# A change to a kernel

A Trainium2 kernel in raw Bass. Each change is traced through the code before it is run; then its result is given, and at the end why.

## The inputs

From the reference program:

~~~python
D_MODEL = 1024
BATCH = 1
SEQ = 2048
DEPTH = 2
MIX_WIDTH = D_MODEL
POOL_WINDOWS = (2, 4, 8, 16)
POOL_WIDTH = MIX_WIDTH // 2
POOL_GROUP = POOL_WIDTH // len(POOL_WINDOWS)
HGRN_WIDTH = MIX_WIDTH - POOL_WIDTH
HGRN_EXPAND = 128
HGRN_HEADS = HGRN_WIDTH // HGRN_EXPAND
HGRN_HEAD_I = HGRN_WIDTH // HGRN_HEADS
HGRN_FDIM = HGRN_HEADS * HGRN_EXPAND
HGRN_CHUNK = 64
EVEN_IN = POOL_WIDTH + 2 * HGRN_FDIM + HGRN_WIDTH + MIX_WIDTH
RWKV_HEAD = 64
RWKV_HEADS = MIX_WIDTH // RWKV_HEAD
DECAY_LORA = 64
ICL_LORA = 64
VALUE_LORA = 32
N_EVEN = (DEPTH + 1) // 2
N_ODD = DEPTH // 2
NORM_EPS = 1e-6
LNX_EPS = 64e-5
F32 = jnp.float32
kernel_name = "hybrid_pool_hgrn2_rwkv7_adaln"
_drawn_inputs = setup_inputs
def setup_inputs(seed: int = 0) -> dict:
    key = jax.random.key(seed)
    ks = iter(jax.random.split(key, 32))
    def nrm(shape, scale):
        return scale * jax.random.normal(next(ks), shape, F32)
    D, W = D_MODEL, MIX_WIDTH
    return {
        "x": nrm((BATCH, SEQ, D), 1.0),
        "c": nrm((BATCH, D), 1.0),
        "ada_w": nrm((DEPTH, D, 3 * D), D ** -0.5),
        "ada_b": nrm((DEPTH, 3 * D), 0.01),
        "pre_g": 1.0 + nrm((DEPTH, D), 0.05),
        "post_g": 1.0 + nrm((DEPTH, D), 0.05),
        "ev_w_in": nrm((N_EVEN, D, EVEN_IN), D ** -0.5),
        "ev_w_out": nrm((N_EVEN, W, D), W ** -0.5),
        "pool_w": nrm((N_EVEN, len(POOL_WINDOWS), POOL_GROUP, POOL_GROUP), POOL_GROUP ** -0.5),
        "pool_scale": 1.0 + nrm((N_EVEN, POOL_WIDTH), 0.1),
        "hgrn_lb_logits": nrm((N_EVEN, HGRN_FDIM), 0.5),
        "hgrn_onorm_g": 1.0 + nrm((N_EVEN, HGRN_WIDTH), 0.05),
        "rw_mu": jax.random.uniform(next(ks), (N_ODD, 6, D), F32),
        "rw_w_rkvz": nrm((N_ODD, 4, D, W), D ** -0.5),
        "rw_w0": jax.random.uniform(next(ks), (N_ODD, W), F32, -5.0, 0.0),
        "rw_w1": nrm((N_ODD, D, DECAY_LORA), D ** -0.5),
        "rw_w2": nrm((N_ODD, DECAY_LORA, W), 0.1 * DECAY_LORA ** -0.5),
        "rw_a0": nrm((N_ODD, W), 0.1),
        "rw_a1": nrm((N_ODD, D, ICL_LORA), D ** -0.5),
        "rw_a2": nrm((N_ODD, ICL_LORA, W), 0.1 * ICL_LORA ** -0.5),
        "rw_k_k": 0.85 + nrm((N_ODD, W), 0.05),
        "rw_k_a": 1.0 + nrm((N_ODD, W), 0.05),
        "rw_r_k": nrm((N_ODD, RWKV_HEADS, RWKV_HEAD), 0.1),
        "rw_lnx_g": 1.0 + nrm((N_ODD, W), 0.05),
        "rw_lnx_b": nrm((N_ODD, W), 0.01),
        "rw_w_out": nrm((N_ODD, W, D), W ** -0.5),
        "rw_v0": nrm((N_ODD - 1, W), 0.1),
        "rw_v1": nrm((N_ODD - 1, D, VALUE_LORA), D ** -0.5),
        "rw_v2": nrm((N_ODD - 1, VALUE_LORA, W), 0.1 * VALUE_LORA ** -0.5),
    }
def setup_inputs(seed=0):
    import zlib
    import numpy as np
    out = dict(_drawn_inputs(seed))
    spreads = {}
    factors = {'ada_b': 2.941,
     'rw_w1': 7.691,
     'rw_w2': 8.0,
     'rw_a0': 2.972,
     'rw_lnx_g': 3.032,
     'rw_lnx_b': 8.0}
    for name, (base, spread) in spreads.items():
        noise = np.random.default_rng([zlib.crc32(name.encode()), seed]).standard_normal(out[name].shape)
        drawn = base * np.exp(spread * noise) if base else spread * noise
        out[name] = jnp.asarray(drawn.astype(out[name].dtype))
    for name, factor in factors.items():
        out[name] = (out[name] * factor).astype(out[name].dtype)
    return out
~~~

## The kernel

This version passes the check below. Parts that the changes do not touch are left out, as marked.

~~~python
from contextlib import ExitStack
import concourse.bass as bass
import concourse.mybir as mybir
from concourse.alu_op_type import AluOpType as ALU
ACT = mybir.ActivationFunctionType
F32 = mybir.dt.float32
I32 = mybir.dt.int32
U8 = mybir.dt.uint8
ds = bass.ds
P = 128
D = 1024
KC = D // P
SEQ = 2048
TB = 512
JT = TB // P
HG = 4
RP = 8
NP = 6
HC = 128
LEVELS = 7
# ... lines 21 to 36 stand in the diff
BANKM = [("lo", 0), ("rk", 0)] + [x for v in range(SEQ // TB * RP)
                                  for x in [("bk", v)] + ([("rk", v + 1)] if v + 1 < SEQ // TB * RP else [])
                                  + ([("lo", (v + 3) // RP)] if (v + 3) % RP == 0 and v + 3 < SEQ // TB * RP else [])] \
    + [("var", SEQ // TB * RP - 1)]
def turn(order, what, v):
    return order.index((what, v))
# ... lines 43 to 59 left out
NU = NB * RP
LORA_SLOT = 0
OUT1_ORDER = [2, 0, 1, 3, 4, 5, 6, 7]
def slot_uses():
    uses = [[x for b in range(NB) for x in ([("hg", b, g) for g in range(HG)] if s < NP else []) + [("o0", b)]]
            for s in range(SLOTS)]
    for v in range(NU):
        b, p = v // RP, v % RP
        if p == 0:
            uses[0].append(("lo", b))
        for i, m in enumerate("krvz"):
            uses[i].append((m, v))
        for i, last in ((0, 2), (1, 2), (2, 1), (3, 1)):
            if b and p == last:
                uses[i].append(("o", b - 1))
    for i in range(4):
        uses[i].append(("o", NB - 1))
# ... lines 77 to 89 left out
    def wait(self, n=None):
# ... lines 91 to 96 left out
def build(nc, io, n_blocks=SEQ // TB):
    ctx = ExitStack()
    with ctx:
        def sb(name, shape, dt=F32):
            return ctx.enter_context(nc.sbuf_tensor(name, shape, dt))
        bank = [ctx.enter_context(nc.psum_tensor(f"bank{i}", [P, 512], F32)) for i in range(8)]
        MS, XB, UZ, YB = bank[4], bank[5], bank[6], bank[7]
        OB = bank[5]
        LV = [bank[6], bank[7]]
        IV = [bank[2], bank[3]]
# ... lines 107 to 120 left out
        ident64 = sb("ident64", [P, 64])
        cent64 = sb("cent64", [P, 64])
        umask = sb("umask", [P, 32], U8)
        r_Q = sb("r_Q", [P, 2, NCH * 64])
        ident = sb("ident", [P, 128])
# ... lines 126 to 142 left out
        h_uf, h_uq, h_vT, h_ugp, h_ugh = ([hview(TB) for _ in range(2)] for _ in range(5))
        h_U = [hview(16 + TB) for _ in range(2)]
        h_sq, h_sgp, h_e1, h_en, h_l2, h_k, h_cum = (hview(TB) for _ in range(7))
        h_D = [hview(TB) for _ in range(2)]
        h_Z = [hview(TB) for _ in range(2)]
        h_sc, h_ec, h_kd, h_kdT, h_pp, h_sqo, h_rn = (hview(TB) for _ in range(7))
# ... lines 149 to 175 left out
        r_AR = [rview(1024) for _ in range(2)]
        r_BK, r_BKt = rview(1024), rview(1024)
        r_Gs = [rview(2048) for _ in range(2)]
        r_VT = rview(TB)
        r_U, r_xs, r_pm = rview(64), rview(64), rview(64)
        xy_at = rpos[0]
        r_X = rview(TB)
        r_Y = [rview(TB) for _ in range(2)]
        r_bv = [rview(TB) for _ in range(2)]
        r_y, r_yd = rview(TB), rview(TB)
        r_z = [rview(TB) for _ in range(2)]
        r_sw, r_cs, r_av, r_k, r_v, r_r, r_ta, r_tb, r_km = (rview(TB) for _ in range(9))
        r_zs = r_pv = r_tb
        r_kn = r_k
        r_ec = [rview(NCH) for _ in range(2)]
# ... lines 191 to 203 left out
        m_ge = wring[:, 4, 512:640]
        m_le = wring[:, 4, 640:768]
        names = """su_rows su_post su_iota su_tr su_param su_csig su_cond su_lbe su_acc su_accd su_mm
        su_done passed own_dve own_act own_pool r_load h1 h1_save n_std n_xn n_tr n_ev_act n_ev_dve w2_in pw_in
        pw_free hp_ready hp_ev h_sig h_gate h_sp h_en h_enc h_l2 h_lsu h_k h_cum h_ec h_dif h_e h_z h_lv h_lvc h_dk h_ek
# ... lines 209 to 215 stand in the diff
        x_pre = [ctx.enter_context(nc.semaphore(f"x_pre{j}")) for j in range(JT)]
        x_out = [ctx.enter_context(nc.semaphore(f"x_out{j}")) for j in range(JT)]
        r_save = [ctx.enter_context(nc.semaphore(f"r_save{j}")) for j in range(JT)]
        w_in = [ctx.enter_context(nc.semaphore(f"w_in{s}")) for s in range(SLOTS)]
        w_used = [ctx.enter_context(nc.semaphore(f"w_used{s}")) for s in range(SLOTS)]
# ... lines 221 to 238 left out
        def gs_at(c, h):
            return ((2 * (c // 4) + h) * 4 + c % 4) * P
        def first(t, m):
            return t.rearrange("p (a x m) -> p a x m", x=2, m=m)[:, :, 0, :]
        def second(t, m):
            return t.rearrange("p (a x m) -> p a x m", x=2, m=m)[:, :, 1, :]
        def packed(t, m):
            return t.rearrange("p (a m) -> p a m", m=m)
        def half_of(h):
            return slice(64 * h, 64 * h + 64)
        @block.sync
        def _(sp):
            n_rows = 0
            for src, at, dst in (
# ... lines 253 to 263 left out
                sp.dma_start(dst[at:at + src.shape[0], :], src).then_inc(S["su_rows"], 16)
                n_rows += 1
            assert n_rows == 14
            for i in range(2 * KC):
# ... lines 268 to 270 left out
                if i % KC == 0:
                    if i:
                        sp.wait_ge(S["su_accd"], 1)
                    sp.dma_start(postb[i // KC], io["post_g"][i // KC:i // KC + 1, :].to_broadcast([P, D])).then_inc(S["su_post"], 16)
                    sp.dma_start(gpost[i // KC], io["ada_b"][i // KC:i // KC + 1, 2 * D:3 * D].to_broadcast([P, D])).then_inc(S["su_post"], 16)
# ... lines 276 to 388 left out
        def _(pe):
            pe.wait_ge(S["su_iota"], 6)
            pe.wait_ge(S["su_rows"], 14 * 16)
            pe.transpose(MS[:, 0:N_A], rowsA[0:N_A, :], ident[0:N_A, 0:N_A]).then_inc(S["su_tr"], 1)
            pe.transpose(XB[:, 0:N_B], rowsB[0:N_B, :], ident[0:N_B, 0:N_B]).then_inc(S["su_tr"], 1)
# ... lines 394 to 434 left out
            def hgrn_mix(b, g):
# ... lines 436 to 451 left out
                for n in range(LEVELS + 1):
# ... lines 453 to 456 left out
                    for c in range(JT):
                        cc = slice(c * HC, (c + 1) * HC)
# ... lines 459 to 465 left out
                pe.matmul(MS[:, :], poolw[:, :], h_pp, start=True, stop=True).then_inc(S["h_po"], 1)
# ... lines 467 to 469 left out
                for c in range(JT):
                    cc = slice(c * HC, (c + 1) * HC)
# ... lines 472 to 477 left out
                for c in range(JT):
                    cc = slice(c * HC, (c + 1) * HC)
# ... lines 480 to 486 left out
                    pe.matmul(MS[:, 0:HC], h_kdT[:, cc], h_vT[q][:, cc], start=True, stop=True).then_inc(S["h_sz"], 1)
# ... lines 488 to 490 left out
                pe.matmul(MS[:, :], ones[:, :], h_sqo, start=True, stop=True).then_inc(S["h_ss"], 1)
# ... lines 492 to 499 left out
            def out_proj(b, l, early=True):
                if l == 0:
                    pe.wait_ge(S["h_y"], 1 + (b + 1) * HG)
                else:
                    pe.wait_ge(S["r_done"], 1 + (b + 1) * RP)
# ... lines 505 to 523 left out
            def lora_down(B):
# ... lines 525 to 527 left out
                pe.wait_ge(S["ms_free"], turn(BANKM, "lo", B))
                w = wring[:, LORA_SLOT, :].rearrange("p (k e) -> p k e", k=KC)
                for k in range(KC):
                    pe.matmul(MS[0:64, :], w[:, k, 0:64], xmv[2][:, k, :], start=(k == 0), stop=(k == KC - 1))
                    mm = pe.matmul(MS[64:128, :], w[:, k, 64:128], xmv[3][:, k, :], start=(k == 0), stop=(k == KC - 1))
                mm.then_inc(S["ms_ready"], 1)
            def project(v, m, n0, n1):
                w = wring[:, m, :].rearrange("p (k e) -> p k e", k=KC)
                for k in range(n0, n1):
                    if k == 0:
                        if m == PROJ_Z:
                            pe.wait_ge(S["b1_free"], turn(BANK1, "z", v))
                        else:
                            pe.wait_ge(S["b0_free"], turn(BANK0, "krv"[m], v))
                        pe.wait_ge(w_in[m], (use(m, "krvz"[m], v) + 1) * 16)
                    if v % RP == 0:
                        pe.wait_ge(S["mx"], mix_at(v // RP, MIX_K + m) + k + 1)
                    mm = pe.matmul(bank[1 if m == PROJ_Z else 0][:, :], w[:, k, :], xmv[MIX_OF[m]][:, k, :],
                                   start=(k == 0), stop=(k == KC - 1))
                if n1 == KC:
                    mm.then_inc(S["b1_ready"] if m == PROJ_Z else S["b0_ready"], 1)
            def lora_up(v, i):
# ... lines 550 to 552 left out
                pe.wait_ge(S["b1_free"], turn(BANK1, "wa"[i], v))
                r = half_of(i)
                pe.matmul(bank[1][:, :], w2a2[r, v % 2, :], lora[r, :], start=True, stop=True).then_inc(S["b1_ready"], 1)
            def key_sum(v):
                pe.wait_ge(S["r_ksq"], v + 1)
                pe.wait_ge(S["b1_free"], turn(BANK1, "ks", v))
                pe.matmul(bank[1][:, :], blk[:, :], r_ta, start=True, stop=True).then_inc(S["b1_ready"], 1)
            def bonus_sum(v):
                pe.wait_ge(S["r_rk"], v + 1)
                pe.wait_ge(S["ms_free"], turn(BANKM, "rk", v))
                pe.matmul(MS[:, :], blk[:, :], r_ta, start=True, stop=True).then_inc(S["ms_ready"], 1)
            def variance(v):
                pe.wait_ge(S["y_sb"], v + 1)
                if v == NU - 1:
                    pe.wait_ge(S["ms_free"], turn(BANKM, "var", v))
                    pe.matmul(MS[:, :], blk[:, :], r_yd, start=True, stop=True).then_inc(S["ms_ready"], 1)
                else:
                    pe.wait_ge(S["b1_free"], turn(BANK1, "var", v))
                    pe.matmul(bank[1][:, :], blk[:, :], r_yd, start=True, stop=True).then_inc(S["b1_ready"], 1)
            def turn_values(v):
                pe.wait_ge(S["b0_free"], turn(BANK0, "v", v) + 1)
                for c in range(NCH):
                    for h in range(2):
                        r = half_of(h)
# ... lines 577 to 592 stand in the diff
                pe.wait_ge(S["bkt"], v)
                pe.wait_ge(S["ixy"], v * 2 * LV_INV)
                for c in range(NCH):
                    for h in range(2):
                        r = half_of(h)
                        mm = pe.matmul(SCORES[2 * (c // 4) + h][:, c % 4 * P:(c % 4 + 1) * P], r_BK[r, c * P:(c + 1) * P],
                                       r_AR[v % 2][r, c * P:(c + 1) * P], start=True, stop=True)
                        if c % 4 == 3:
# ... lines 601 to 640 stand in the diff
                    else:
                        e = 4 * len(EARLY_K[1])
                        out_early(n_blocks - 1, 1, e * (3 * c + gap) // (3 * NCH), e * (3 * c + gap + 1) // (3 * NCH))
# ... lines 644 to 650 stand in the diff
                    pe.wait_ge(S["bkt"], v + 1)
                    pe.wait_ge(S["ms_free"], turn(BANKM, "bk", v) + 1)
                    pe.wait_ge(S["y_sb"], v)
                    if v + 1 < NU:
                        pe.wait_ge(S["sc_free"], (v + 1) * 4 + 2)
# ... lines 656 to 672 stand in the diff
                mm.then_inc(S["ch_yv"], 1)
# ... lines 674 to 680 stand in the diff
                    mm = pe.matmul(YB[r, cc], r_U[s, :], G[s, g + 64:g + P], start=False, stop=True)
                mm.then_inc(S["y_ready"], 1)
                if c + 1 < NCH:
                    keys_values(c + 1)
                ahead(2)
            def quarter(v, x):
                if v < 0:
                    invert(0, INV_CUT[6 * x], INV_CUT[6 * x + 6])
# ... lines 689 to 691 left out
            def period(v):
                inv, pre = v + 1 < NU, v + 2 < NU
                if v < 0:
                    project(0, PROJ_V, 0, KC)
                    bonus_sum(0)
# ... lines 697 to 705 stand in the diff
                        pe.wait_ge(S["ms_free"], turn(BANKM, "bk", v) + 1)
                        pe.wait_ge(S["v_tok"], v + 1)
                        pe.wait_ge(S["bkt"], v + 1)
                        pe.wait_ge(S["y_sb"], v)
# ... lines 710 to 720 stand in the diff
                        variance(v - 1)
                    if inv:
                        bonus_sum(v + 1)
                        project(v + 1, PROJ_V, 5, 6)
                        scores(v + 1)
                        project(v + 1, PROJ_V, 6, KC)
                if not inv:
                    pe.wait_ge(S["b0_free"], turn(BANK0, "v", v) + 1)
                    pe.wait_ge(S["b1_free"], turn(BANK1, "var", v - 1) + 1)
                quarter(v, 0)
                if pre:
                    lora_up(v + 2, 0)
                    project(v + 2, PROJ_K, 0, KC)
                    lora_up(v + 2, 1)
                quarter(v, 1)
                if pre:
                    key_sum(v + 2)
                    project(v + 2, PROJ_R, 0, KC)
                quarter(v, 2)
                if inv:
                    project(v + 1, PROJ_Z, 0, KC)
                else:
                    pe.wait_ge(S["r_done"], 1 + v)
# ... lines 744 to 760 left out
            project(0, PROJ_K, 0, KC)
            lora_up(0, 1)
            key_sum(0)
            project(0, PROJ_R, 0, KC)
# ... lines 765 to 769 left out
        def _(act):
            own = Own(act, S["own_act"])
            act.wait_ge(S["su_tr"], 2)
            act.copy(PA[:, :], MS[:, 0:N_A]).then_inc(S["su_param"], 1)
            act.copy(PB[:, :], XB[:, 0:N_B]).then_inc(S["su_param"], 1)
# ... lines 775 to 803 left out
            def hgrn_evac(b, g, i):
# ... lines 805 to 810 left out
                act.copy(dst, bank[(NP * q + i) % 4][:, :]).then_inc(S["hp_ev"], 1)
# ... lines 812 to 842 left out
            def hgrn_act(b, g):
# ... lines 844 to 864 left out
                act.copy(h_kdT, MS[:, :]).then_inc(S["h_kdT"], 1)
# ... lines 866 to 874 left out
            def out_squares(b, l, gi):
                n0 = (l * n_blocks + b) * 8
                for j in GROUPS[gi]:
                    for n in (2 * j, 2 * j + 1):
                        act.wait_ge(S["op_ready"], n0 + n + 1)
# ... lines 880 to 897 left out
            def lora_act(B):
                act.wait_ge(S["ms_ready"], turn(BANKM, "lo", B) + 1)
                act.nop().then_inc(w_used[LORA_SLOT], 1)
                act.activation(lora[0:64, :], MS[0:64, :], ACT.Tanh).then_inc(S["lo_r"], 1)
                own(act.copy(lora[64:128, :], MS[64:128, :]))
                own.wait()
                act.nop().then_inc(S["lo_r"], 1)
                act.nop().then_inc(S["ms_free"], 1)
            def mix(B, kind, k0=0, k1=KC):
                for k in range(k0, k1):
                    if k == 0:
# ... lines 909 to 911 left out
                        if kind in (MIX_K, MIX_R):
                            act.wait_ge(S["ms_ready"], turn(BANKM, "lo", B) + 1)
                        elif B:
                            m = {MIX_W: "k", MIX_A: "r", MIX_V: "v", MIX_Z: "z"}[kind]
                            if m == "z":
                                act.wait_ge(S["b1_ready"], turn(BANK1, m, B * RP - 1) + 1)
                            else:
                                act.wait_ge(S["b0_ready"], turn(BANK0, m, B * RP - 1) + 1)
                    c = MIX_MU[kind] * KC + k
                    act.mul(xmv[MIX_TO[kind]][:, k, :], h_in[:, k, 1:1 + TB], omu[:, c:c + 1]).then_inc(S["mx_a"], 1)
            def project_evac(v, m):
                if m == PROJ_Z:
                    act.wait_ge(S["b1_ready"], turn(BANK1, "z", v) + 1)
                    act.nop().then_inc(w_used[m], 1)
                    act.wait_ge(S["r_done"], v)
                    act.copy(r_z[v % 2], bank[1][:, :]).then_inc(S["b1_free"], 1)
                    return
                act.wait_ge(S["b0_ready"], turn(BANK0, "krv"[m], v) + 1)
                act.nop().then_inc(w_used[m], 1)
                act.wait_ge(S["v_tr" if m == PROJ_V else "r_arbk"], v)
                act.copy((r_k, r_r, r_v)[m], bank[0][:, :]).then_inc(S["b0_free"], 1)
            def key_squares(v):
                act.wait_ge(S["b0_free"], turn(BANK0, "k", v) + 1)
                if v:
                    act.wait_ge(S["ms_ready"], turn(BANKM, "rk", v - 1) + 1)
                act.activation(r_ta, r_k, ACT.Square, scale=PB[:, v % RP + ROWS_B["k_k"]:v % RP + ROWS_B["k_k"] + 1]).then_inc(S["r_ksq"], 1)
            def lora_evac(v, i):
                act.wait_ge(S["b1_ready"], turn(BANK1, "wa"[i], v) + 1)
# ... lines 940 to 944 left out
            def gate(v):
                act.wait_ge(S["b1_free"], turn(BANK1, "z", v) + 1)
                act.wait_ge(S["r_arbk"], min(v + 2, NU))
                act.activation(r_zs, r_z[v % 2], ACT.Sigmoid).then_inc(S["r_sig"], 1)
            def y_copy(v):
                act.wait_ge(S["y_ready"], (v + 1) * NCH)
                act.wait_ge(S["r_done"], 1 + v)
                act.copy(r_y, YB[:, :])
                act.activation(r_yd, YB[:, :], ACT.Square).then_inc(S["y_sb"], 1)
            def turned(v):
                act.wait_ge(S["v_tr"], v + 1)
                act.copy(r_VT, XB[:, :]).then_inc(S["v_tok"], 1)
                act.wait_ge(S["ms_ready"], turn(BANKM, "bk", v) + 1)
                act.copy(r_BKt[:, 0:512], MS[:, :]).then_inc(S["ms_free"], 1)
# ... lines 959 to 978 stand in the diff
                    return
                for c in range(2 * x, 2 * x + 2):
                    if c == 0:
                        act.wait_ge(S["r_arbk"], v + 1)
                    act.wait_ge(S["ch_m"], v * NCH + c)
                    act.mul(r_pm, Mall[:, v % RP, :], r_ec[v % 2][:, c:c + 1]).then_inc(S["ch_pm"], 1)
                    if v + 1 < NU:
                        inverse_copies(v + 1, INV_CUT[3 * c], INV_CUT[3 * c + 3])
            def period_act(v):
                inv, pre = v + 1 < NU, v + 2 < NU
                B = (v + 3) // RP
                first, second_ = v + 3 == B * RP and B < n_blocks, v + 2 == B * RP and 0 < B < n_blocks
# ... lines 991 to 1002 left out
                if v >= 1:
                    act.wait_ge(S["b1_ready"], turn(BANK1, "var", v - 1) + 1)
                    act.copy(r_yd, bank[1][:, :]).then_inc(S["b1_free"], 1)
                if inv:
                    project_evac(v + 1, PROJ_V)
# ... lines 1008 to 1022 left out
                if v >= 1:
                    act.wait_ge(S["b1_free"], turn(BANK1, "var", v - 1) + 1)
                    own(act.activation(r_yd, r_yd, ACT.Ln, bias=eps_lnx, scale=1.0 / RC))
# ... lines 1026 to 1028 left out
                if first:
# ... lines 1030 to 1036 left out
                if v >= 1:
                    act.activation(r_yd, r_yd, ACT.Exp, scale=-0.5).then_inc(S["r_var"], 1)
                if first:
                    mix(B, MIX_A)
                quarter_act(v, 3)
                if inv:
                    project_evac(v + 1, PROJ_Z)
                if first:
# ... lines 1045 to 1099 left out
            act.wait_ge(S["ms_ready"], turn(BANKM, "var", NU - 1) + 1)
            own(act.activation(r_yd, MS[:, :], ACT.Ln, bias=eps_lnx, scale=1.0 / RC))
            own.wait()
            act.nop().then_inc(S["ms_free"], 1)
            act.activation(r_yd, r_yd, ACT.Exp, scale=-0.5).then_inc(S["r_var"], 1)
# ... lines 1105 to 1109 left out
        def _(dve):
            own = Own(dve, S["own_dve"])
            V = dve
            def step(ins):
# ... lines 1114 to 1127 left out
            V.tensor_scalar(ident[:, :], m_x, 0.0, None, ALU.is_equal).then_inc(S["su_iota"], 3)
# ... lines 1129 to 1201 left out
            for sem in [S["hp_ev"], S["h_y"], S["h_pooled"], S["pw_free"], S["r_done"], S["w2_free"]] + w_used:
# ... lines 1203 to 1234 left out
            def hgrn_decays(b, g):
# ... lines 1236 to 1240 left out
                V.wait_ge(S["h_rst"], 1)
# ... lines 1242 to 1249 left out
            def hgrn(b, g):
# ... lines 1251 to 1258 left out
                def scores(n):
# ... lines 1260 to 1262 left out
                    if n == 0:
                        V.tensor_tensor(sc, lv, ident[:, None, :].to_broadcast([P, JT, HC]), ALU.mult).then_inc(S["h_lvc"], 1)
# ... lines 1265 to 1292 left out
                V.tensor_tensor(dv, cv, cv[:, :, HC - 1:HC].to_broadcast([P, JT, HC]), ALU.subtract).then_inc(S["h_dk"], 1)
# ... lines 1294 to 1311 left out
                for c in range(JT):
                    V.wait_ge(S["h_sz"], U * JT + c + 1)
                    V.wait_ge(S["h_s"], U * (JT + 1) + c + 1)
                    V.scalar_tensor_tensor(out=Scur[:, :], in0=Scur[:, :], scalar=h_ec[:, c * HC + HC - 1:c * HC + HC],
                                           in1=MS[:, 0:HC], op0=ALU.mult, op1=ALU.add).then_inc(S["h_s"], 1)
# ... lines 1317 to 1322 left out
            def residual(b, l, gi):
# ... lines 1324 to 1326 left out
                for j in range(j0, j1):
# ... lines 1328 to 1331 left out
                    for h in range(2):
# ... lines 1333 to 1336 left out
                        step(V.scalar_tensor_tensor(out=t, in0=bank[n][:, :], scalar=stat[:, 1, 8 + j:9 + j], in1=gpost[l][:, hh],
# ... lines 1338 to 1352 left out
            def cv(t):
                return t.rearrange("p (c t) -> p c t", t=RC)
            def rwkv_scan(v):
                V.wait_ge(S["b1_free"], turn(BANK1, "w", v) + 1)
                step(V.tensor_tensor_scan(r_cs, reset64[:, :], r_sw, 0.0, ALU.mult, ALU.add))
                V.tensor_tensor(r_sw, r_cs, r_sw, ALU.subtract).then_inc(S["r_scan"], 1)
            def rwkv_key(v):
                V.wait_ge(S["b1_free"], turn(BANK1, "a", v) + 1)
                V.wait_ge(S["b0_free"], turn(BANK0, "k", v) + 1)
                step(V.tensor_scalar(r_km, r_av, par("k_a", v), omka[:, v % RP:v % RP + 1], ALU.mult, ALU.add))
                own(V.tensor_tensor(r_km, r_km, r_k, ALU.mult))
                V.wait_ge(S["b1_ready"], turn(BANK1, "ks", v) + 1)
# ... lines 1365 to 1368 left out
            def rwkv_rates(v):
                V.wait_ge(S["r_rs"], v + 1)
                step(V.scalar_tensor_tensor(out=r_kn, in0=r_k, scalar=par("k_k", v), in1=r_tb, op0=ALU.mult, op1=ALU.mult))
                V.nop().then_inc(S["k_used"], 1)
                own(V.tensor_tensor(r_av, r_kn, r_av, ALU.mult))
                V.wait_ge(S["b0_free"], turn(BANK0, "r", v) + 1)
                V.scalar_tensor_tensor(out=r_ta, in0=r_r, scalar=par("r_k", v), in1=r_km, op0=ALU.mult, op1=ALU.mult)\
                    .then_inc(S["r_rk"], 1)
            def rwkv_operands(v):
                V.wait_ge(S["r_dec"], v + 1)
                if v:
                    V.wait_ge(S["ms_ready"], turn(BANKM, "bk", v - 1) + 1)
                    V.wait_ge(S["bk_tr"], v)
                ar, bk = (t.rearrange("p (c x t) -> p c x t", x=2, t=RC) for t in (r_AR[v % 2], r_BK))
                own.wait()
                own(V.tensor_copy(r_ec[v % 2][:, :, None], cv(r_cs)[:, :, RC - 1:RC]))
                own(V.scalar_tensor_tensor(out=ar[:, :, 0, :], in0=cv(r_kn), scalar=-1.0, in1=cv(r_sw), op0=ALU.mult, op1=ALU.mult))
                own(V.tensor_tensor(ar[:, :, 1, :], cv(r_r), cv(r_cs), ALU.mult))
                for h in range(2):
                    r = half_of(h)
                    own(V.tensor_tensor(bk[r, :, h, :], cv(r_km)[r], cv(r_pv)[r], ALU.mult))
                    own(V.tensor_tensor(bk[r, :, 1 - h, :], cv(r_av)[r], cv(r_pv)[r], ALU.mult))
                own.wait()
                V.nop().then_inc(S["r_arbk"], 1)
            def rwkv_masks(v):
                G, Y = r_Gs[v % 2], r_Y[v % 2]
                if v > 1:
                    V.wait_ge(S["y_ready"], (v - 1) * NCH)
                for i in range(4):
                    V.wait_ge(S["sc_ready"], v * 4 + i + 1)
                    V.tensor_tensor(G[:, i * 512:(i + 1) * 512].rearrange("p (n e) -> p n e", e=P),
                                    SCORES[i][:, :].rearrange("p (n e) -> p n e", e=P),
                                    gmask[:, None, :].to_broadcast([P, 4, P]), ALU.mult).then_inc(S["sc_free"], 1)
                V.wait_ge(S["x_set"], v + 1)
# ... lines 1403 to 1434 stand in the diff
                    V.tensor_copy(r_xs, XB[:, 0:64]).then_inc(S["ch_xs"], 1)
                    ahead(c, 0)
                    V.wait_ge(S["ch_u"], v * NCH + c + 1)
                    V.tensor_copy(r_U, XB[:, 64:128]).then_inc(S["ch_us"], 1)
                    ahead(c, 1)
                    V.wait_ge(S["ch_z"], v * NCH + c + 1)
                    V.wait_ge(S["ch_pm"], v * NCH + c + 1)
                    V.scalar_tensor_tensor(out=M, in0=UZ[:, 0:64], scalar=r_ec[v % 2][:, c:c + 1],
                                           in1=r_pm, op0=ALU.mult, op1=ALU.add).then_inc(S["ch_m"], 1)
                    ahead(c, 2)
            def rwkv_gate(v):
                V.wait_ge(S["r_sig"], v + 1)
                own(V.tensor_tensor(r_z[v % 2], r_z[v % 2], r_zs, ALU.mult))
            def rwkv_finish(v):
                V.wait_ge(S["r_var"], v + 1)
                step(V.scalar_tensor_tensor(out=r_y, in0=r_y, scalar=par("lnx_g", v), in1=r_yd, op0=ALU.mult, op1=ALU.mult))
                step(V.scalar_tensor_tensor(out=r_y, in0=r_y, scalar=par("lnx_b", v), in1=r_bv[v % 2], op0=ALU.add, op1=ALU.add))
                V.tensor_tensor(yTv[:, v % RP, :], r_y, r_z[v % 2], ALU.mult).then_inc(S["r_done"], 1)
            def rwkv_bonus(v):
                V.wait_ge(S["ms_ready"], turn(BANKM, "rk", v) + 1)
                V.wait_ge(S["b0_free"], turn(BANK0, "v", v) + 1)
                V.tensor_tensor(r_bv[v % 2], MS[:, :], r_v, ALU.mult).then_inc(S["ms_free"], 1)
            def rwkv_period(v):
                inv, pre = v + 1 < NU, v + 2 < NU
                B = (v + 3) // RP
                first, second_ = v + 3 == B * RP and B < n_blocks, v + 2 == B * RP and 0 < B < n_blocks
                third = v + 1 == (v + 1) // RP * RP and 0 < v + 1 < NU
                if inv:
# ... lines 1463 to 1470 left out
                if inv:
# ... lines 1472 to 1482 left out
                if first:
# ... lines 1484 to 1491 left out
                if inv:
                    rwkv_bonus(v + 1)
                if first:
# ... lines 1495 to 1541 left out
        def _(gp):
            own = Own(gp, S["own_pool"])
            gp.iota(i_s, [[0, 128]], base=0, channel_multiplier=1).then_inc(S["su_iota"], 1)
            gp.iota(i_t, [[1, 128]], base=0, channel_multiplier=0).then_inc(S["su_iota"], 1)
            gp.iota(i_r, [[1, TB]], base=0, channel_multiplier=0).then_inc(S["su_iota"], 1)
            def windows(b, gg, q):
# ... lines 1548 to 1550 left out
                gp.wait_ge(S["h_pooled"], 1 + U)
                gp.wait_ge(S["hp_ev"], 1 + U * NP + PROJ_U + 1)
                own(gp.tensor_copy(uu[:, 0:16], halo[:, g:g + 1, :]))
                own.wait()
                own(gp.tensor_copy(halo[:, g:g + 1, :], uu[:, TB:TB + 16]))
                src = uu
                for w in range(HG):
                    o = 1 << w
                    lo = 2 * o - 1
                    ins = gp.tensor_tensor(ws[:, w, lo:528], src[:, lo:528], src[:, lo - o:528 - o], ALU.add)
# ... lines 1561 to 1563 left out
                gp.nop().then_inc(S["h_win"], 1)
                own.restart()
            own(gp.memset(reset128, 1.0))
            own.wait()
            gp.memset(reset128.rearrange("p (c t) -> p c t", t=HC)[:, :, 0:1], 0.0).then_inc(S["h_rst"], 1)
            for b in range(n_blocks):
                if b:
                    gp.wait_ge(S["h_y"], 1 + b * HG)
                for j in range(JT):
                    gp.dma_start(xm[:, XP + j * D:XP + (j + 1) * D], x_v[b:b + 1][0][:, j, :]).then_inc(x_pre[j], 16)
                for gg in range(HG // 2):
                    for q in range(2):
                        windows(b, gg, q)
            gp.wait_ge(S["h1_save"], n_blocks * 16)
# ... lines 1578 to 1584 stand in the diff
                for t in (r_X, r_Y[v % 2]):
                    own(gp.tensor_copy(t.rearrange("p (c e) -> p c e", e=64), ident64[:, None, :].to_broadcast([P, NCH, 64])))
# ... lines 1587 to 1593 stand in the diff
_INS = ["x", "c", "ada_w", "ada_b", "pre_g", "post_g", "ev_w_in", "ev_w_out", "pool_w", "pool_scale", "hgrn_lb_logits",
        "hgrn_onorm_g", "rw_mu", "rw_w_rkvz", "rw_w0", "rw_w1", "rw_w2", "rw_a0", "rw_a1", "rw_a2", "rw_k_k", "rw_k_a",
        "rw_r_k", "rw_lnx_g", "rw_lnx_b", "rw_w_out"]
def kernel(**inputs):
    import numpy as _np
# ... lines 1599 to 1611 left out
~~~

## The check

Each version is built for the chip and then run in the instruction-level simulator with its race detector on. The run must end, and the outputs must be finite and agree with the reference within bounds. A version can fail by a data race, a semaphore race, a deadlock, NaN or inf, wrong values, a read of memory that it has not written, or a refusal by the build. The simulator fills memory that was never written with NaN and refuses most reads of bytes that still belong to an earlier tile. The race detector takes semaphore waits and drains, with what follows from them, as order. Queue order serves between TensorE's matmuls and transposes, except in the row-tile case below; on another engine it does not order a compute instruction's write after an earlier compute instruction's read, whatever the distance. It also counts as data races, when nothing orders them, two engines on one PSUM bank and 32-partition quadrant, reads included; two matmuls from different row tiles of one tiling mode into one bank and quadrant; and two Pool instructions in which different Q7 cores both read or both write the same 16 partitions, the cores being counted from each operand's start partition. A wait on an engine's compute instruction covers its earlier compute instructions. Most reads of SBUF or PSUM bytes last written under another tensor's name are refused, padding included.

## Change 1, to the kernel above

~~~diff
--- before.py
+++ after.py
@@ -21,16 +21,24 @@
 RC = 64
 NCH = TB // RC
 LV_INV = 5
-INV_PARTS = 6 * LV_INV
+INV_PARTS = 4 * LV_INV
 ARENA = 19760
 GROUPS = [(0, 1), (2,), (3,)]
 EARLY_K = [[0, 1, 2, 4, 5, 6], [0, 1, 2, 3, 4, 5, 6]]
 PROJ_K, PROJ_R, PROJ_V, PROJ_Z = range(4)
-QUARTER_INV = [[2, 1, 2, 1, 2, 0], [2, 1, 2, 1, 2, 0], [2, 1, 1, 1, 2, 0], [2, 1, 1, 1, 2, 0]]
+QUARTER_INV = [[1, 0, 1, 0, 2, 1], [1, 0, 2, 1, 0, 1], [2, 1, 0, 1, 0, 2], [1, 0, 1, 0, 1, 1]]
 INV_CUT = [0]
 for _n in sum(QUARTER_INV, []):
     INV_CUT.append(INV_CUT[-1] + _n)
 assert INV_CUT[-1] == INV_PARTS
+def inverse_part(n):
+    return (1 + (n - 1) // 4, (n - 1) % 4) if n else (0, 0)
+COPY_CUT = [[] for _ in range(3 * NCH)]
+for _x in range(3 * NCH):
+    for _n in range(INV_CUT[_x], INV_CUT[_x + 1]):
+        if inverse_part(_n)[1] == 0:
+            COPY_CUT[_x].append((inverse_part(_n)[0], 0))
+            COPY_CUT[_x if _x % 6 == 5 else _x + 1].append((inverse_part(_n)[0], 1))
 BANK0 = [(m, v) for v in range(SEQ // TB * RP) for m in "krv"]
 BANK1 = [x for v in range(SEQ // TB * RP) for x in ([("var", v - 3)] if v >= 3 else []) + [("w", v), ("a", v), ("ks", v)]
          + ([("z", v - 1)] if v else [])] + [(m, SEQ // TB * RP - i) for m, i in (("var", 3), ("z", 1), ("var", 2))]
@@ -209,7 +217,7 @@
         h_kd h_kt h_kdT h_qd h_win h_pp h_po h_pooled h_s h_sz h_o h_osq h_ss h_rn h_y op_ready op_std ob
         mx_a mx lo_in lo_r b0_ready b0_free b1_ready b1_free ms_ready ms_free w2_free
         r_ksq r_tbm r_rs r_scan r_dec k_used r_rk r_arbk v_tr v_tok bk_tr bkt sc_ready sc_free
-        h_rst x_set q_set y0 iq_ready iq ixy_ready ixy ch_x ch_xs ch_yv ch_u ch_us ch_z ch_m ch_pm y_ready y_sb r_sig r_var r_done""".split()
+        h_rst x_set q_set y0 iq_ready iqo_ready iq ixy_ready ixo_ready ixy ch_x ch_xs ch_yv ch_u ch_us ch_z ch_m ch_pm y_ready y_sb r_sig r_var r_done""".split()
         S = {n: ctx.enter_context(nc.semaphore(n)) for n in names}
         su_ada = [ctx.enter_context(nc.semaphore(f"su_ada{i}")) for i in range(4)]
         x_in = [ctx.enter_context(nc.semaphore(f"x_in{j}")) for j in range(JT)]
@@ -577,16 +585,17 @@
                         mm = pe.matmul(XB[r, c * RC:(c + 1) * RC], r_v[r, c * RC:(c + 1) * RC], cent64[r, :],
                                        start=True, stop=True)
                 mm.then_inc(S["v_tr"], 1)
-            def turn_keys(v, x):
+            def turn_keys(v):
                 pe.wait_ge(S["r_arbk"], v + 1)
-                if x:
-                    pe.wait_ge(S["ch_m"], v * NCH)
-                else:
-                    pe.wait_ge(S["ms_free"], turn(BANKM, "bk", v))
-                for c in range(4):
-                    mm = pe.transpose((UZ if x else MS)[:, c * P:(c + 1) * P], r_BK[:, (4 * x + c) * P:(4 * x + c + 1) * P],
-                                      ident[:, :])
-                mm.then_inc(S["bk_tr"] if x else S["ms_ready"], 1)
+                pe.wait_ge(S["ms_free"], turn(BANKM, "bk", v))
+                pe.wait_ge(S["ch_m"], v * NCH)
+                for c in range(NCH):
+                    for h, x in ((0, 0), (1, 1), (0, 1), (1, 0)):
+                        r = half_of(h)
+                        mm = pe.matmul((UZ if h else MS)[half_of(x), c * RC:(c + 1) * RC],
+                                       r_BK[r, c * P + 64 * x:c * P + 64 * x + 64], ident64[r, :], start=True, stop=True)
+                        if c == NCH - 1 and h != x:
+                            mm.then_inc(S["bk_tr"] if h else S["ms_ready"], 1)
             def scores(v):
                 pe.wait_ge(S["r_arbk"], v + 1)
                 pe.wait_ge(S["v_tok"], v)
@@ -601,40 +610,73 @@
                             mm.then_inc(S["sc_ready"], 1)
             def invert(v, n0, n1):
                 G, Y = r_Gs[v % 2], r_Y[v % 2]
+                def tile(c, h):
+                    return half_of(1 - h), half_of(h if c >= 4 else 1 - h), slice(c * 64, c * 64 + 64), c % 4 * 32
+                def start_of(c, h, k):
+                    p, q, cc, at = tile(c, h)
+                    return pe.matmul(packed(IV[c // 4][q if k else p, at:at + 32], 1 << k), G[p, gs_at(c, h):gs_at(c, h) + 64],
+                                     first(X[p, cc] if k else ident64[p, :], 1 << k), start=True, stop=True)
+                def columns(c, h, k):
+                    p, q, cc, at = tile(c, h)
+                    return pe.matmul(packed(IV[c // 4][p, 128 + at:160 + at], 1 << k), Y[q, cc], first(r_Q[q, k % 2, cc], 1 << k),
+                                     start=True, stop=True)
+                def transposes(c, h, k):
+                    p, q, cc, at = tile(c, h)
+                    return pe.matmul(packed(IV[c // 4][q, 256 + at:288 + at], 1 << k), r_Q[q, k % 2, cc], second(Y[q, cc], 1 << k),
+                                     start=True, stop=True)
+                X = r_X
                 for n in range(n0, n1):
-                    k, i = (0, n) if n < 2 else (1 + (n - 2) // 6, (n - 2) % 6)
-                    g = i if i < 2 else i % 2 if k == LV_INV else (i - 2) // 2
-                    m = 1 << k
-                    each = [(c, h, half_of(1 - h), slice(c * 64, c * 64 + 64), (c - 4 * g) * 32)
-                            for c in range(4 * g, 4 * g + 4) for h in range(2)]
-                    if i < 2:
+                    k, step = inverse_part(n)
+                    if step == 0:
                         if k == 0:
                             pe.wait_ge(S["sc_free"], v * 4 + 4)
                         elif k == 1:
-                            pe.wait_ge(S["iq"], v * 12 + g + 1)
+                            pe.wait_ge(S["iq"], v * 12 + 2)
                         else:
-                            pe.wait_ge(S["ixy"], v * 10 + 2 * (k - 2) + g + 1)
-                        for c, h, r, cc, at in each:
-                            mm = pe.matmul(packed(IV[g][r, at:at + 32], m), G[r, gs_at(c, h):gs_at(c, h) + 64],
-                                           first(r_X[r, cc] if k else ident64[r, :], m), start=True, stop=True)
-                        mm.then_inc(S["iq_ready"], 1)
-                        continue
-                    pe.wait_ge(S["iq"], v * 12 + 2 * k + g + 1)
-                    if i % 2 == 0 and k < LV_INV:
+                            pe.wait_ge(S["ixy"], v * 10 + 2 * (k - 2) + 2)
+                        for c in range(4):
+                            for h in range(2):
+                                mm = start_of(c, h, k)
+                                if c == 3:
+                                    mm.then_inc(S["iq_ready"], 1)
+                            for h in range(2):
+                                mm = start_of(c + 4, h, k)
+                                if c == 3 and k != 1:
+                                    mm.then_inc(S["iqo_ready"], 1)
+                            if k == 1:
+                                for h in range(2):
+                                    p, q, cc, at = tile(c + 4, h)
+                                    mm = pe.matmul(IV[1][q, 256 + at:288 + at], ident64[p, :],
+                                                   second(G[p, gs_at(c + 4, h):gs_at(c + 4, h) + 64], 1), start=True, stop=True)
+                                    if c == 3:
+                                        mm.then_inc(S["iqo_ready"], 1)
+                    elif step < 3:
+                        g = step - 1
+                        pe.wait_ge(S["iq"], v * 12 + 2 * k + g + 1)
                         if k == 1:
-                            pe.wait_ge(S["y0"], v + 1)
-                        for c, h, r, cc, at in each:
-                            pe.matmul(packed(IV[g][r, 128 + at:160 + at], m), Y[r, cc], first(r_Q[r, k % 2, cc], m),
-                                      start=True, stop=True)
+                            pe.wait_ge(S["y0"], 2 * v + g + 1)
+                        for c in range(4 * g, 4 * g + 4):
+                            for h in range(2):
+                                mm = transposes(c, h, k)
+                                if c == 4 * g + 3 and (g or k == LV_INV):
+                                    mm.then_inc(S["ixy_ready"], 1)
                     else:
-                        for c, h, r, cc, at in each:
-                            mm = pe.matmul(packed(IV[g][r, 256 + at:288 + at], m), r_Q[r, k % 2, cc], second(Y[r, cc], m),
-                                           start=True, stop=True)
-                        mm.then_inc(S["ixy_ready"], 1)
+                        pe.wait_ge(S["ixy_ready"], 4 * (v * LV_INV + k - 1) + 2)
+                        for c in range(4):
+                            for h in range(2):
+                                mm = columns(c, h, k)
+                                if c == 3:
+                                    mm.then_inc(S["ixy_ready"], 1)
+                            for h in range(2):
+                                mm = columns(c + 4, h, k)
+                                if c == 3:
+                                    mm.then_inc(S["ixo_ready"], 1)
             def chunk(v, c):
                 G, AR, Y, M = r_Gs[v % 2], r_AR[v % 2], r_Y[v % 2], Mall[:, v % RP, :]
                 heads = [(h, half_of(h), half_of(1 - h), gs_at(c, h)) for h in range(2)]
                 cc = slice(c * RC, (c + 1) * RC)
+                def at(c, h):
+                    return half_of(h if c >= 4 else 1 - h)
                 def ahead(gap):
                     if v + 1 < NU:
                         invert(v + 1, INV_CUT[3 * c + gap], INV_CUT[3 * c + gap + 1])
@@ -644,7 +686,7 @@
                 def keys_values(c):
                     for h in range(2):
                         r, g = half_of(h), gs_at(c, h)
-                        pe.matmul(XB[half_of(1 - h), 0:64], G[r, g:g + 64], r_VT[r, c * RC:(c + 1) * RC], start=True, stop=False)
+                        pe.matmul(XB[at(c, h), 0:64], G[r, g:g + 64], r_VT[r, c * RC:(c + 1) * RC], start=True, stop=False)
                 if c == 0:
                     pe.wait_ge(S["ixy"], (v + 1) * 2 * LV_INV)
                     pe.wait_ge(S["v_tok"], v + 1)
@@ -656,17 +698,17 @@
                     keys_values(0)
                 pe.wait_ge(S["ch_m"], v * NCH + c)
                 for h, r, s, g in heads:
-                    mm = pe.matmul(XB[s, 0:64], AR[r, c * P:c * P + 64], M[r, :], start=False, stop=True)
+                    mm = pe.matmul(XB[at(c, h), 0:64], AR[r, c * P:c * P + 64], M[r, :], start=False, stop=True)
                 mm.then_inc(S["ch_x"], 1)
                 pe.wait_ge(S["y_ready"], v * NCH + c)
                 for h, r, s, g in heads:
                     pe.matmul(YB[r, cc], M[r, :], AR[r, c * P + 64:(c + 1) * P], start=True, stop=False)
                 for h, r, s, g in heads:
-                    pe.matmul(UZ[r, 0:64], r_BKt[r, c * P + 64 * h:c * P + 64 * h + 64], r_VT[r, cc], start=True, stop=False)
+                    pe.matmul(UZ[r, 0:64], r_BKt[r, 512 * h + c * RC:512 * h + (c + 1) * RC], r_VT[r, cc], start=True, stop=False)
                 ahead(0)
                 pe.wait_ge(S["ch_xs"], v * NCH + c + 1)
                 for h, r, s, g in heads:
-                    mm = pe.matmul(XB[s, 64:128], Y[s, cc], r_xs[s, :], start=True, stop=True)
+                    mm = pe.matmul(XB[s, 64:128], Y[at(c, h), cc], r_xs[at(c, h), :], start=True, stop=True)
                 mm.then_inc(S["ch_u"], 1)
                 for h, r, s, g in heads:
                     mm = pe.matmul(YB[r, cc], r_VT[r, cc], G[r, g + 64:g + P], start=False, stop=False)
@@ -674,7 +716,7 @@
                 ahead(1)
                 pe.wait_ge(S["ch_us"], v * NCH + c + 1)
                 for h, r, s, g in heads:
-                    mm = pe.matmul(UZ[r, 0:64], r_BKt[s, c * P + 64 * h:c * P + 64 * h + 64], r_U[s, :], start=False, stop=True)
+                    mm = pe.matmul(UZ[r, 0:64], r_BKt[s, 512 * h + c * RC:512 * h + (c + 1) * RC], r_U[s, :], start=False, stop=True)
                 mm.then_inc(S["ch_z"], 1)
                 pe.wait_ge(S["ch_yv"], v * NCH + c + 1)
                 for h, r, s, g in heads:
@@ -697,9 +739,8 @@
                     scores(0)
                 else:
                     turn_values(v)
-                    turn_keys(v, 0)
+                    turn_keys(v)
                     if v > RP and v % RP == 1:
-                        turn_keys(v, 1)
                         pe.wait_ge(S["b0_free"], turn(BANK0, "v", v + 1))
                         pe.wait_ge(S["b1_free"], turn(BANK1, "var", v - 1))
                         pe.wait_ge(S["ixy"], (v + 1) * 2 * LV_INV)
@@ -710,11 +751,7 @@
                         out_proj(v // RP - 1, 1, early=False)
                         pe.wait_ge(S["ob"], 8 * n_blocks + 8 * (v // RP - 1) + 2)
                     if inv:
-                        project(v + 1, PROJ_V, 0, 3)
-                    if not (v > RP and v % RP == 1):
-                        turn_keys(v, 1)
-                    if inv:
-                        project(v + 1, PROJ_V, 3, 5)
+                        project(v + 1, PROJ_V, 0, 5)
                     if v > RP and v % RP == 1:
                         pe.wait_ge(S["ob"], 8 * n_blocks + 8 * (v // RP))
                     if v:
@@ -959,20 +996,23 @@
                 act.wait_ge(S["bk_tr"], v + 1)
                 act.copy(r_BKt[:, 512:1024], UZ[:, :]).then_inc(S["bkt"], 1)
             def inverse_copies(v, n0, n1):
-                for n in range(max(n0, 2), n1):
-                    k, i = 1 + (n - 2) // 6, (n - 2) % 6
-                    if k < LV_INV and i not in (3, 5) or k == LV_INV and i < 2:
+                for n in range(n0, n1):
+                    k, step = inverse_part(n)
+                    if k == LV_INV and step:
+                        g = step - 1
+                        act.wait_ge(S["ixy_ready"], 4 * (v * LV_INV + k - 1) + 2 * g + 2)
+                        act.copy(second(r_Y[v % 2][:, 256 * g:256 * g + 256], 1 << k), packed(IV[g][:, 256:384], 1 << k))\
+                            .then_inc(S["ixy"], 1)
+                    if step < 3:
                         continue
-                    g, m = (i - 2) // 2 if k < LV_INV else i % 2, 1 << k
-                    act.wait_ge(S["ixy_ready"], v * 2 * LV_INV + 2 * (k - 1) + g + 1)
-                    if k < LV_INV:
-                        t = TB * (1 + v % 2) + m
+                    act.wait_ge(S["ixy_ready"], 4 * (v * LV_INV + k))
+                    for g in range(2):
+                        if g:
+                            act.wait_ge(S["ixo_ready"], 2 * (v * (LV_INV - 1) + k))
+                        t, m = TB * (1 + v % 2) + (1 << k), 1 << k
                         xy = arena[:, xy_at:xy_at + 2 * t].rearrange("p (z t) -> p z t", z=2)
                         act.copy(xy[:, :, 256 * g:256 * g + 256].rearrange("p z (a x m) -> p z a x m", x=2, m=m)[:, :, :, 0, :],
                                  IV[g][:, 128:384].rearrange("p (z a m) -> p z a m", z=2, m=m)).then_inc(S["ixy"], 1)
-                    else:
-                        act.copy(second(r_Y[v % 2][:, 256 * g:256 * g + 256], m), packed(IV[g][:, 256:384], m))\
-                            .then_inc(S["ixy"], 1)
             def quarter_act(v, x):
                 if v < 0:
                     inverse_copies(0, INV_CUT[6 * x], INV_CUT[6 * x + 6])
@@ -1403,32 +1443,32 @@
                 V.wait_ge(S["sc_free"], v * 4 + 4)
                 for h in range(2):
                     s = half_of(1 - h)
-                    y = Y[s, :].rearrange("p (a c x z) -> p a c x z", a=2, c=4, z=2)[:, :, :, :, 1]
-                    n = G[s, :].rearrange("p (a h c x z) -> p a h c x z", a=2, h=2, c=4, z=2)[:, :, h, :, 0:32, 1]
-                    for a in range(2):
-                        own(V.copy_predicated(y[:, a], umask[s, None, :].to_broadcast([64, 4, 32]), n[:, a]))
+                    y = Y[s, 0:256].rearrange("p (c x z) -> p c x z", c=4, z=2)[:, :, :, 1]
+                    n = G[s, :].rearrange("p (a h c x z) -> p a h c x z", a=2, h=2, c=4, z=2)[:, 0, h, :, 0:32, 1]
+                    own(V.copy_predicated(y, umask[s, None, :].to_broadcast([64, 4, 32]), n))
                 own.wait()
                 V.nop().then_inc(S["y0"], 1)
-            def rwkv_inverse(v, n0, n1):
-                for n in range(n0, n1):
-                    k, g = (0, n) if n < 2 else (1 + (n - 2) // 6, (n - 2) % 6)
-                    if g > 1:
-                        continue
+            def rwkv_inverse(v, copies):
+                for k, g in copies:
                     m = 1 << k
                     dst = r_Q[:, k % 2, :] if k else r_X
-                    V.wait_ge(S["iq_ready"], v * 12 + 2 * k + g + 1)
+                    V.wait_ge(S["iqo_ready"] if g else S["iq_ready"], 2 * (v * (LV_INV + 1) + k + 1))
                     if k:
                         V.wait_ge(S["q_set"], v * LV_INV + max(k - 2, 0))
                     V.copy_predicated(first(dst[:, 256 * g:256 * g + 256], m).rearrange("p (c a) m -> p c a m", c=4),
                                       first(smask[:, k, :], m)[:, None].to_broadcast([P, 4, 32 // m, m]),
                                       packed(IV[g][:, 0:128], m).rearrange("p (c a) m -> p c a m", c=4)).then_inc(S["iq"], 1)
+                    if k == 1 and g:
+                        V.copy_predicated(second(r_Y[v % 2][:, 256:512], 1).rearrange("p (c a) m -> p c (a m)", c=4),
+                                          umask[:, None, :].to_broadcast([P, 4, 32]),
+                                          IV[1][:, 256:384].rearrange("p (c x) -> p c x", c=4)).then_inc(S["y0"], 1)
             def rwkv_quarter(v, x):
                 if v < 0:
-                    rwkv_inverse(0, INV_CUT[6 * x], INV_CUT[6 * x + 6])
+                    rwkv_inverse(0, sum(COPY_CUT[6 * x:6 * x + 6], []))
                     return
                 def ahead(c, gap):
                     if v + 1 < NU:
-                        rwkv_inverse(v + 1, INV_CUT[3 * c + gap], INV_CUT[3 * c + gap + 1])
+                        rwkv_inverse(v + 1, COPY_CUT[3 * c + gap])
                 M = Mall[:, v % RP, :]
                 for c in range(2 * x, 2 * x + 2):
                     V.wait_ge(S["ch_x"], v * NCH + c + 1)
@@ -1578,7 +1618,8 @@
             for j in range(JT):
                 gp.wait_ge(r_save[j], n_blocks * 16)
             for v in range(NU):
-                gp.wait_ge(S["iq_ready"], v * 12)
+                gp.wait_ge(S["iq_ready"], 2 * v * (LV_INV + 1))
+                gp.wait_ge(S["iqo_ready"], 2 * v * (LV_INV + 1))
                 gp.wait_ge(S["ixy"], v * 2 * LV_INV)
                 if v > 1:
                     gp.wait_ge(S["y_ready"], (v - 1) * NCH)
@@ -1587,7 +1628,8 @@
                 own.wait()
                 gp.nop().then_inc(S["x_set"], 1)
                 for k in range(1, LV_INV + 1):
-                    gp.wait_ge(S["ixy_ready"], v * 2 * LV_INV + 2 * k)
+                    gp.wait_ge(S["ixy_ready"], 4 * (v * LV_INV + k))
+                    gp.wait_ge(S["ixo_ready"], 2 * (v * (LV_INV - 1) + min(k, LV_INV - 1)))
                     gp.tensor_copy(r_Q[:, k % 2, :].rearrange("p (c e) -> p c e", e=64),
                                    ident64[:, None, :].to_broadcast([P, NCH, 64])).then_inc(S["q_set"], 1)
             own.restart()
~~~

### Trace

1. Hunks.
- Constants: `INV_PARTS` becomes 20, with new `QUARTER_INV`, `inverse_part` and `COPY_CUT`.
- New semaphores `iqo_ready`, `ixo_ready`.
- `turn_keys`: 64×64 matmuls, head 0 into `MS`, head 1 into `UZ`.
- `invert`: four steps per level; chunks 4–7 use crossed halves of `IV[1]`.
- `chunk`: `at(c, h)` on `XB`, `Y`, `r_xs`; new `r_BKt` columns.
- `period`: one `turn_keys`, then `project(.., 0, 5)`.
- `inverse_copies`: new waits.
- `rwkv_masks` seeds only `Y[s, 0:256]`; `rwkv_inverse` seeds the rest.
- Pool: new waits.

2. Cuts. The rows sum to 5+5+6+4 = 20, so the assert holds. n=0 is (0,0), n=1..4 is level 1, and n=17..19 is level 5, steps 0–2. PE slots: 0:n0, 2:n1, 4:n2–3, 5:n4, 6:n5, 8:n6–7, 9:n8, 11:n9, 12:n10–11, 13:n12, 15:n13, 17:n14–15, 18:n16, 20:n17, 22:n18, 23:n19. DVE copies: level 0 in slots 0,1; level 1 in 2,3; level 2 in 6,7; level 3 both in 11; level 4 in 15,16; level 5 in 20,21.

3. Counts per v.
- `iq_ready` gets 2 per level, 12 in all. `iqo_ready` also gets 12; at k=1 its pair comes from the extra matmuls. DVE waits `2*(6v+k+1)`, which is 2, 4, … 12 at v=0.
- `ixy_ready` for k<5 gets 2 at step 2 and 2 at step 3; for k=5 it gets 2+2. The total is 20. ACT waits `4*(5v+k)`, and at k=5 it waits 20v+18 and 20v+20.
- `ixo_ready` gets 8; ACT waits `2*(4v+k)`.
- `iq` stays 12 and `ixy` 10. `y0` gets 2: masks, then the k=1 copy, matching `2*v+g+1`.
Each wait on a paired semaphore is even and so needs both row tiles. At v=31 the targets are 384, 640 and 256, equal to the totals.

4. Do two row tiles meet in `IV[1]`? The Trainium skill, "PSUM — Partial Sum Buffer", states that different row tiles may not write one bank together and that software must order them. For c≥4, p=1−h and q=h.
- k=0 writes half p from rows p. k=1 writes half q from rows p, behind `iq >= 12v+2`, which follows `iqo_ready`.
- The extra k=1 matmul uses rows p into half q, the same tile as `start_of`.
- `transposes` uses rows q into half q, behind `iq >= 12v+2k+2`.
- `columns` uses rows q into half p, where the other head's transposes wrote from rows p. `pe.wait_ge(S["ixy_ready"], 4*(..k-1)+2)` is met by exactly those two last transposes (2 at v=0, k=1).
- The next `start_of` waits for both `ixy` copies.
In `IV[0]` p=q throughout, so each half sees a single row tile.

5. Two engines on one `IV` bank? After the second `iq_ready` increment PE writes only `IV[1]` while DVE reads `IV[0]`. Step 1 re-enters `IV[0]` behind `iq` 2k+1. At k=1 DVE reads `IV[1][:, 256:384]` after its `iq` increment; step 2 overwrites those columns, but `y0 >= 2v+2` comes from that very read. ACT's g=0 copy overlaps only `columns(7)` in `IV[1]`, reading `Y[:, 256:]` while ACT writes below 256. ACT's g=1 copy waits on `ixo_ready`. At k=5 ACT reads `IV[0]` after step 1, while DVE and PE use `IV[1]`.

6. Values in group 1. `G` and `X` sit in p, and Q lands in q. `Y` must sit in q: `ident64[p]ᵀ·second(G[p, 64 cols], 1)` moves the odd columns there, the same elements as the old `n[:, 1]`, masked by `umask`, which the old code read on both halves. `columns` returns X to p and `transposes` returns Y to q. Both heads fill all 128 partitions of `128:384` before ACT copies. The seed write into `r_Y` follows the `x_set` wait in `rwkv_masks`. Its only PSUM tensor input is the data. The output is 2-D with 32 columns against a moving operand of [64,32,1]; the element counts agree, and the Trainium skill does not say more on rank.

7. `chunk`. For c≥4, `keys_values` and the `AR` matmul both go rows h into `XB[h, 0:64]`, start then accumulate. `r_xs` therefore holds head h in half h, matching `Y[at]`. The U matmul goes rows h into `XB[1-h, 64:128]` behind `ch_xs`, so `r_U[s]` keeps its place. `keys_values(c+1)` re-enters after `ch_us`, which follows `ch_u` and DVE's read. At c=3→4 the half changes tile, and the same `ch_xs`/`ch_us` waits cover it. `turn_values(v+1)` follows c=7's `ch_us`.

8. `turn_keys`. `MS` gets only rows 0–63 and `UZ` only rows 64–127. The last writers are (0,1) and (1,0), which carry `ms_ready` and `bk_tr`, once each. `r_BKt[x, 512h+64c..]` is block x of head h, transposed. `bk[r,:,h]` holds the keys, so `r_BKt[r, 512h..]` pairs with `r_VT`, and `r_BKt[s, ..]` pairs with `r_U`. `ms_free` and `ch_m >= 8v` keep both old waits. `rwkv_operands` still waits on both signals before rewriting `r_BK`. The `ch_m` wait now comes before `project(0,5)`; it needs the previous period's `ch_z` and `ch_pm`, both issued earlier.

9. Pool. The X reset waits for 12v on both ready semaphores, covering every read of `r_X`. The reset of `r_Q[k%2]` waits `ixy_ready` 4(5v+k) and `ixo_ready`, clamped to 8v+8 at k=5, where no columns run. DVE at k=3 needs `q_set` 5v+1, given after slot 5.

10. Deadlock. PE slot 2 needs DVE slot 1, which needs `ch_u` of c=0, issued before. Slot 4 needs slot 3, slot 8 needs 7, slot 12 needs 11, slot 17 needs 16, and slots 22 and 23 need 20 and 21; each DVE slot needs earlier PE work. Slot 6 needs ACT's n4 copy (c=1), slot 11 needs n8 (c=3), slot 15 needs n12 (c=4) and slot 20 needs n16 (c=6). In each case ACT gives `ch_pm` first. Slot 20 is directly followed by the `ch_m` wait for c=7, which needed that ACT quarter already. For v<0 the `_x % 6 == 5` rule keeps both level-3 copies in quarter 1. The work between quarters, `SCORES` and the semaphore total are left out.

11. Weighing. No fault was found in counts, row tiles, bank sharing, layout or wait order. The riskiest new access is `columns(c+4, …)` writing `IV[1]` from the other row tile, closed by `pe.wait_ge(S["ixy_ready"], 4 * (v * LV_INV + k - 1) + 2)`. Next is the overwrite of `IV[1][:, 256:384]`, closed by the `y0` wait. The version should pass.

Verdict before the run: it passes the check (chance of passing: 82 in 100).

### Result

The version passed the check.

## Why change 1 passed

A near version failed with a data race:

~~~text
PsumBankConflict: PSUM bank conflict (core 0): DVE READ(bank3) and the earlier PE WRITE(bank3) both use PSUM bank 3, partitions 0-31, and nothing orders them: the earlier instruction is PE instruction #2601 and engine DVE is only synchronized with PE instructions through #2600.
Prior Instruction I-4477 :  PE Matmult out=[dt.float32@bank3_set+352:[[512, 64], [1, 32]]] in=[dt.float32@arena_set+1270145:[[19760, 64], [2, 32]], dt.float32@ident64_set+4096:[[64, 64], [1, 64]]] start_tensor_calc=True stop_tensor_calc=True tile_size=(64, 64) tile_position=(64, 0)  update:S[y0_ready]++1
[cut]
~~~

From that version to this one (the hunks that bear on the fault; 3 others are left out):

~~~diff
--- before.py
+++ after.py
@@ -221,5 +218,5 @@
         mx_a mx lo_in lo_r b0_ready b0_free b1_ready b1_free ms_ready ms_free w2_free
         r_ksq r_tbm r_rs r_scan r_dec k_used r_rk r_arbk v_tr v_tok bk_tr bkt sc_ready sc_free
-        h_rst x_set q_set y0 y0_ready iq_ready iqo_ready iq ixy_ready ixo_ready ixy ch_x ch_xs ch_yv ch_u ch_us ch_z ch_m ch_pm y_ready y_sb r_sig r_var r_done""".split()
+        h_rst x_set q_set y0 iq_ready iqo_ready iq ixy_ready ixo_ready ixy ch_x ch_xs ch_yv ch_u ch_us ch_z ch_m ch_pm y_ready y_sb r_sig r_var r_done""".split()
         S = {n: ctx.enter_context(nc.semaphore(n)) for n in names}
         su_ada = [ctx.enter_context(nc.semaphore(f"su_ada{i}")) for i in range(4)]
@@ -645,5 +642,5 @@
                             for h in range(2):
                                 mm = start_of(c + 4, h, k)
-                                if c == 3:
+                                if c == 3 and k != 1:
                                     mm.then_inc(S["iqo_ready"], 1)
                             if k == 1:
@@ -653,18 +650,17 @@
                                                    second(G[p, gs_at(c + 4, h):gs_at(c + 4, h) + 64], 1), start=True, stop=True)
                                     if c == 3:
-                                        mm.then_inc(S["y0_ready"], 1)
-                    elif step == 1:
-                        pe.wait_ge(S["iq"], v * 12 + 2 * k + 1)
+                                        mm.then_inc(S["iqo_ready"], 1)
+                    elif step < 3:
+                        g = step - 1
+                        pe.wait_ge(S["iq"], v * 12 + 2 * k + g + 1)
                         if k == 1:
-                            pe.wait_ge(S["y0"], 2 * v + 1)
-                        for c in range(4):
+                            pe.wait_ge(S["y0"], 2 * v + g + 1)
+                        for c in range(4 * g, 4 * g + 4):
                             for h in range(2):
                                 mm = transposes(c, h, k)
-                                if k == LV_INV and c == 3:
+                                if c == 4 * g + 3 and (g or k == LV_INV):
                                     mm.then_inc(S["ixy_ready"], 1)
-                    elif step == 2:
-                        pe.wait_ge(S["iq"], v * 12 + 2 * k + 2)
-                        if k == 1:
-                            pe.wait_ge(S["y0"], 2 * v + 2)
+                    else:
+                        pe.wait_ge(S["ixy_ready"], 4 * (v * LV_INV + k - 1) + 2)
                         for c in range(4):
                             for h in range(2):
@@ -1470,5 +1460,4 @@
                                       packed(IV[g][:, 0:128], m).rearrange("p (c a) m -> p c a m", c=4)).then_inc(S["iq"], 1)
                     if k == 1 and g:
-                        V.wait_ge(S["y0_ready"], 2 * (v + 1))
                         V.copy_predicated(second(r_Y[v % 2][:, 256:512], 1).rearrange("p (c a) m -> p c (a m)", c=4),
                                           umask[:, None, :].to_broadcast([P, 4, 32]),
~~~

The tightest spot is `IV[1]` (`bank[3]`) at k=1, step 0. There PE issues `start_of(c + 4, h, k)` and then the extra seed matmuls into `IV[1][q, 256 + at:288 + at]`, while DVE's next copy reads `IV[1][:, 0:128]`. The Trainium skill, "PSUM — Partial Sum Buffer", states that two engines on one bank and quadrant collide even at disjoint columns, so the guard goes by bank, not by address.

The passing version keeps this with `if c == 3 and k != 1` and by moving the `iqo_ready` pair onto the seed matmuls. DVE's wait `2 * (v * (LV_INV + 1) + k + 1)`, which is 4 at v=0, k=1, is then reached only after the last PE writes of that step, one per row tile.

The near version raised `iqo_ready` on `start_of(7, …)` and gave the seed matmuls `y0_ready`, which DVE waited on only before its second copy. The message fits. The prior write carries `update:S[y0_ready]++1` and targets column 352 = 256 + 96 (c=3). Its rows start at 64 and its output is partitions 0–63, so h=0. DVE was synchronized through #2600, one short of #2601. The DVE read is cut from the message, but the code fixes it: the matmul issued just before that seed write is `start_of(7, 1, 1)`, which carried the last `iqo_ready` increment, and the DVE read of `IV[1]` between that wait and the `y0_ready` wait is the `iq` copy from `IV[1][:, 0:128]`. The chip was not run.

The trace in hindsight. Step 3 held the deciding fact: at k=1 the `iqo_ready` pair "comes from the extra matmuls". Step 5 did not turn this into the bank question for DVE's read of `IV[1][:, 0:128]`, and step 11 ranked `columns` as riskiest instead.

Step 10 holds in "slots 22 and 23 need 20 and 21". `INV_CUT[22]` is 18, so slot 22 is n18, k=5, step 1, g=0, needing DVE slot 20; slot 23 needs 21. That recount confirms the pairing.

Step 6's rank doubt is settled for the build and simulator. Step 10 rested on left-out lines between quarters, and step 6 on the unprinted contents of `umask`.

To carry over. When extra matmuls are added into a PSUM bank that another engine reads after a ready semaphore, check that the increment sits on the last matmul writing that bank before the read, or on a later one, even when the reader uses other columns.
